# A change to a kernel

A Trainium2 kernel in raw Bass. Each change is traced through the code before it is run; then its result is given, and at the end why.

## The inputs

From the reference program:

~~~python
D_MODEL = 1024
BATCH = 1
SEQ = 512
DEPTH = 2
CHUNK = 64
Q_BLOCK = 128
N_MIXERS = 2
DIFF_HEADS = 8
DIFF_HEAD_DIM = D_MODEL // (2 * DIFF_HEADS)
SB_HEADS = 16
SB_HEAD_DIM = D_MODEL // SB_HEADS
N_GROUPS = 4
EXPERTS_PER_GROUP = 8
N_EXPERTS = N_GROUPS * EXPERTS_PER_GROUP
TOP_K = 2
EXPERT_HIDDEN = D_MODEL // 2
MOE_BLOCK = 128
RMS_EPS = 1e-6
SUBLN_EPS = 1e-5
MEM_LEN = 256
EPS = 1e-6
GLA_HEADS = 4
GLA_DV = 96
GLA_DK = 48
GLA_QK = GLA_HEADS * GLA_DK
GLA_WIDTH = GLA_HEADS * GLA_DV
GLA_GATE_RANK = 16
GLA_TAU = 16.0
GLA_CHUNK = 64
CONV_WIDTH = 256
CONV_K = 3
MLA_HEADS = 6
MLA_NOPE = 64
MLA_ROPE = 32
MLA_V = 64
MLA_Q_RANK = 256
MLA_KV_RANK = 256
MLA_WIDTH = MLA_HEADS * MLA_V
ROPE_BASE = 10000.0
D_MIX = GLA_WIDTH + CONV_WIDTH + MLA_WIDTH
MEM_HEADS = 4
MEM_HEAD_DIM = 128
MEM_INNER = MEM_HEADS * MEM_HEAD_DIM
IN_WIDTH = sum(IN_SPLITS)
_drawn_inputs = setup_inputs
def setup_inputs(seed=0):
    out = dict(first_inputs(seed))
    for name, value in second_inputs(seed + 1).items():
        if name != "x":
            out[name + "_2"] = value
    return out
def setup_inputs(seed=0):
    import zlib
    import numpy as np
    out = dict(_drawn_inputs(seed))
    spreads = {}
    factors = {'norm1_g': 3.373,
     'diff_lambda_k1': 8.0,
     'diff_lambda_q2': 8.0,
     'diff_subln_g': 3.934,
     'router_group_b': 5.185,
     'router_expert_b': 3.932,
     'gla_b_gate_2': 8.0,
     'gla_norm_2': 5.772,
     'mla_q_norm_2': 8.0,
     'mla_kv_norm_2': 8.0,
     'norm_xattn_2': 8.0,
     'norm_mem_2': 8.0,
     'norm_final_2': 2.826}
    for name, (base, spread) in spreads.items():
        noise = np.random.default_rng([zlib.crc32(name.encode()), seed]).standard_normal(out[name].shape)
        drawn = base * np.exp(spread * noise) if base else spread * noise
        out[name] = __import__('jax').numpy.asarray(drawn.astype(out[name].dtype))
    for name, factor in factors.items():
        out[name] = (out[name] * factor).astype(out[name].dtype)
    return out
~~~

## The kernel

This version passes the check below. Parts that the changes do not touch are left out, as marked.

~~~python
import math
from contextlib import ExitStack
import numpy as np
import concourse.bass as bass
from concourse import mybir
F32 = mybir.dt.float32
F32R = mybir.dt.float32r
I32 = mybir.dt.int32
ALU = mybir.AluOpType
ACT = mybir.ActivationFunctionType
AX = mybir.AxisListType.X
P = 128
D = 1024
S = 512
T = S // P
KD = D // P
DEPTH = 2
BANK = 512
BANKS = 8
SLOTS = 4
SLOT = 4096
NEG = -1e30
BIG = float(1 << 20)
DIFF_HEADS = 8
DIFF_LAMBDA_INIT = 0.8 - 0.6 * math.exp(0.0)
SB_HEADS = 16
HD = 64
GROUPS = 4
PER_GROUP = 8
EXPERTS = GROUPS * PER_GROUP
HIDDEN = 512
KH = HIDDEN // P
ROWS = 64
MORE_BLOCKS = 2 * S // ROWS
MAX_BLOCKS = EXPERTS + MORE_BLOCKS
MIN_PAIRS = EXPERTS // 2
MAX_PAIRS = MAX_BLOCKS // 2
TABLE = MAX_BLOCKS + 4
MEM = 256
MT = MEM // P
GH, GDK, GDV, CHUNK = 4, 48, 96, 64
GQK, GV = GH * GDK, GH * GDV
CW = 256
MH, NOPE, ROPE, MV = 6, 64, 32, 64
MQ = NOPE + ROPE
RANK = 256
XH, XD = 4, 128
IN_SPLITS = (GQK, GQK, GV, 16, GV, CW, CW, CW, CW, RANK, RANK, ROPE, MH * MV)
IN_WIDTH = sum(IN_SPLITS)
IN_AT = [sum(IN_SPLITS[:n]) for n in range(len(IN_SPLITS))]
(C_GQ, C_GK, C_GV, C_GLR, C_GGATE, C_CC, C_CB, C_CH, C_CGATE, C_CQ, C_CKV, C_KR, C_MGATE) = IN_AT
WHOLE = IN_WIDTH // BANK
TAIL = IN_WIDTH % BANK
IN_CHUNKS = [(BANK * n, BANK) for n in [4, 5] + list(range(4))]
AFTER_LATENTS, AFTER_TAIL, AFTER_NORM = 1, 2, 3
UNITS = {("qkv", 0): 3 * D // BANK, ("qkv", 1): 3 * D // BANK, ("attn_out", 0): D // BANK,
# ... lines 57 to 93 left out
    def __init__(self, kind, arg, fill, load, turn, residual, scaled, grouped, tiles_before, updates):
        self.kind, self.arg, self.fill, self.load, self.turn, self.residual = kind, arg, fill, load, turn, residual
        self.scaled, self.grouped, self.tiles_before = scaled, grouped, tiles_before
        self.updates = updates
# ... lines 98 to 110 left out
def diff_order():
    order = []
    for what, s in attention_steps(DIFF_HEADS, AHEAD, ()):
        if what == "turned" and s % MOD_EVERY in (MOD_FROM, MOD_FROM + 1) and s // MOD_EVERY < MOD_GROUPS - 1:
            order += [("mod" if s % MOD_EVERY == MOD_FROM else "mod_rest", s // MOD_EVERY + 1)]
        order += [("map0", s), ("map1", s)] if what == "scores" else [(what, s)]
    return order
def diff_fills():
    numbered = [what_s for what_s in diff_order() if what_s[0] != "mod_rest"]
    return {what_s: n for n, what_s in enumerate(numbered)}
# ... lines 121 to 137 left out
def gla_fill(stage, what, h, part=0):
    first = stage.fill + 16
    if what == "update":
        return first + 4 * h + part - (h > 0)
    if what == "scores":
        return first + 4 * h + 2 - (h > 0)
    return first + 4 * h + 6 - 3 * (h == GH - 1)
ROUNDER = 1.5 * 2.0 ** 23
_T0 = 6.28125
_T1 = float(np.float32(np.floor((2 * math.pi - _T0) * 2 ** 20) / 2 ** 20))
TURN = (_T0, _T1, 2 * math.pi - _T0 - _T1)
PI_BELOW = 3.1415925
AHEAD = 2
UNSCALED = ("mix", "xattn")
MOD_CHUNKS = 4
MOD_GROUPS = DEPTH * 6 * D // (MOD_CHUNKS * BANK)
MOD_EVERY = 6
MOD_FROM = 4
N_FIRST = 4
N_MIXER = 7
N_LATE = 2 + 4 + 9
# ... lines 159 to 212 left out
def build_program(nc, x, c, norm1_g, norm2_g, ada_w, ada_b, diff_w_in, diff_w_out,
# ... lines 214 to 220 left out
    TABLE_WIDTH = tables.shape[1]
    plan, last_reader = plan_stages()
    ctx = ExitStack()
    with ctx:
        def sbuf(name, shape, dtype=F32):
            return ctx.enter_context(nc.sbuf_tensor(name, shape, dtype))
        def semaphore(name):
            return ctx.enter_context(nc.semaphore(name))
        def twofold(name, shape):
            with nc.sbuf_tensor(name + "_rounded", [P, math.prod(shape[1:])], F32R) as rounded:
                pass
            return sbuf(name, shape), rounded
        XN, XN_R = twofold("normed_by_token", [P, T, D])
        HT, HT_R = twofold("normed_by_feature", [P, KD, S])
        BIGA, BIGA_R = twofold("projections", [P, T * 3136])
        RING, RING_R = twofold("weight_ring", [P, SLOTS, SLOT])
        X = sbuf("residual", [P, T, D])
        GB = sbuf("gates", [P, 2, D])
        SCR, SCR_R = twofold("scratch", [P, 6144])
        CON = sbuf("constants", [P, TABLE_WIDTH])
        COLS = sbuf("columns", [P, 4, KD])
        GCOL = sbuf("gain_columns", [P, 10, KD])
        PS = ctx.enter_context(nc.psum_tensor("banks", [P, BANKS, BANK], F32))
        QT = BIGA[:, 0:4096].rearrange("p (c s) -> p c s", c=8)
        KT = BIGA[:, 4096:8192].rearrange("p (c s) -> p c s", c=8)
        V = BIGA[:, 8192:12288].rearrange("p (t n) -> p t n", t=T)
        PR = BIGA[:, 0:T * IN_WIDTH].rearrange("p (t n) -> p t n", t=T)
        def const(name):
            a, n = table_at[name]
            return CON[:, a:a + n]
        ident = const("ident")
        ones = const("ones")
        SUMSQ = sbuf("sum_of_squares", [P, 32])
        RSTD = sbuf("reciprocal_rms", [P, 32])
        QUERY_SCALE = RSTD[:, 16:16 + T]
        MX = sbuf("row_max", [P, 4, 2])
        SUM = sbuf("row_sum", [P, 4, 2])
        RCP = sbuf("row_reciprocal", [P, 4, 2])
        LAMV = sbuf("lambda_vectors", [P, 4, HD])
        LAM = sbuf("lambda", [P, 8])
        SUBG = sbuf("subln_gain", [P, 2])
        MODC = sbuf("modulation_columns", [P, 4, KD])
        CCOL = sbuf("condition", [P, 4, KD])
        RW = sbuf("router_weights", [P, KD, GROUPS + EXPERTS])
        RB = sbuf("router_bias", [P, GROUPS + EXPERTS])
        WTS = sbuf("expert_weights", [P, 2, T])
        TABI = sbuf("slot_table", [P, 2, TABLE], I32)
        CTRL = sbuf("block_experts", [1, MAX_BLOCKS + 8], I32)
        ROWS_IN = sbuf("block_rows_in", [P, 1], I32)
        TICK = sbuf("carrier", [P, 1], I32)
        ROWS_OUT = sbuf("block_rows_out", [P, 1], I32)
        ROPES = sbuf("rope_tables", [P, 5, T, ROPE // 2])
        COS, SIN, ANGLE = ROPES[:, 0], ROPES[:, 1], ROPES[:, 2:5]
        CB = ROPES.rearrange("p a t n -> p (a t n)")[:, 0:KD * 32].rearrange("p (k n) -> p k n", k=KD)
        POSI = sbuf("positions", [P, T], I32)
        POSF = sbuf("positions_float", [P, T])
        SIN_T = [ANGLE[:, n] for n in range(3)]
        GW = LAMV[0:32].rearrange("p a n -> p (a n)")[:, 0:GQK]
        GN = RW[:, :, :].rearrange("p k n -> p (k n)")[:, 0:GDV]
        at = table_at["alibi"][0]
        CWT = CON[:, at:at + 3 * CW].rearrange("p (j n) -> p j n", j=3)
        RG = sbuf("rank_gains", [P, 2, 2])
        xn_d = nc.dram_tensor("xn_rows", [S, D], F32, kind="Internal").ap()
        mod_d = nc.dram_tensor("modulation", [DEPTH, 6 * D], F32, kind="Internal").ap()
        y_d = nc.dram_tensor("y_rows", [2 * S, D], F32, kind="Internal").ap()
        memory_d = nc.dram_tensor("memory_keys_values", [DEPTH, P, XH * MEM + MT * XH * XD], F32, kind="Internal").ap()
        bank_full = [semaphore(f"bank_full{n}") for n in range(BANKS)]
        bank_drained = [semaphore(f"bank_drained{n}") for n in range(BANKS)]
        slot_loaded = [semaphore(f"slot_loaded{n}") for n in range(SLOTS)]
        inputs_in = semaphore("inputs_in")
        dve_done = semaphore("dve_done")
        act_done = semaphore("act_done")
        pool_done = semaphore("pool_done")
        def full_wait(eng, n):
            eng.wait_ge(bank_full[n % BANKS], n // BANKS + 1)
        def drained_wait(eng, n):
            eng.wait_ge(bank_drained[n % BANKS], n // BANKS + 1)
        def free_wait(eng, n):
            if n >= BANKS:
                eng.wait_ge(bank_drained[n % BANKS], n // BANKS)
        def loaded_wait(eng, u):
            eng.wait_ge(slot_loaded[u % SLOTS], 16 * (u // SLOTS + 1))
        def bank(n):
            return PS[:, n % BANKS, :]
        def slot(u, width, k=KD):
            return RING[:, u % SLOTS, 0:k * width].rearrange("p (k n) -> p k n", k=k)
        def residual_wait(eng, stage, t=None):
            if stage.residual is None:
                return
            how, n = stage.residual
            tiles = range(T) if t is None else [t]
            if how == "updates":
                eng.wait_ge(residual_written, n - T + 1 + tiles[-1])
            else:
                for tile in tiles:
                    drained_wait(eng, n + 2 * tile)
                    drained_wait(eng, n + 2 * tile + 1)
        residual_written = semaphore("residual_written")
        act_prepared = semaphore("act_prepared")
        dve_prepared = semaphore("dve_prepared")
        sumsq_ready = semaphore("sumsq_ready")
        rstd_ready = semaphore("rstd_ready")
        xn_ready = semaphore("xn_ready")
        chunk_high = semaphore("chunk_high")
        chunk_low = semaphore("chunk_low")
        unit_low = semaphore("unit_low")
        mod_stored = [semaphore(f"mod_stored{n}") for n in range(2)]
        mod_columns_in = semaphore("mod_columns_in")
        mod_gates_in = semaphore("mod_gates_in")
        first_ada_in = [semaphore(f"first_ada_in{n}") for n in range(MOD_CHUNKS)]
        bias_row_in = semaphore("bias_row_in")
        mod_read = semaphore("mod_read")
        squares_ready = semaphore("squares_ready")
        group_sums = semaphore("group_sums")
        group_rstd = semaphore("group_rstd")
        group_normed = semaphore("group_normed")
        negmax_ready = semaphore("negmax_ready")
        diff_exp = semaphore("diff_exp")
        diff_ready = semaphore("diff_ready")
        z_full = semaphore("z_full")
        fail_ready = semaphore("fail_ready")
        chance_ready = semaphore("chance_ready")
        a_ready = semaphore("a_ready")
        fail_padded = semaphore("fail_padded")
        a_turned = semaphore("a_turned")
        a_copied = semaphore("a_copied")
        o_full = semaphore("o_full")
        o_drained = semaphore("o_drained")
        router_in = semaphore("router_in")
        group_shift = semaphore("group_shift")
        even_logits_out = semaphore("even_logits_out")
        group_exp = semaphore("group_exp")
        pair_diff = semaphore("pair_diff")
        pair_exp = semaphore("pair_exp")
        assigned = semaphore("assigned")
        one_hots = semaphore("one_hots")
        blocks_ready = semaphore("blocks_ready")
        xn_stored = semaphore("xn_stored")
        experts_over = semaphore("experts_over")
        expert_banks_over = semaphore("expert_banks_over")
        memory_in = semaphore("memory_in")
        memory_stored = semaphore("memory_stored")
        rows_back = [semaphore(f"rows_back{t}") for t in range(T)]
        weighted = semaphore("weighted")
        gain_in = semaphore("gain_in")
        mixer_in = semaphore("mixer_in")
        tail_split = semaphore("tail_split")
        mixer_up = semaphore("mixer_up")
        soft_in = semaphore("soft_in")
        soft_log = semaphore("soft_log")
        soft_ready = semaphore("soft_ready")
        decays_ready = semaphore("decays_ready")
        decayed = semaphore("decayed")
        pool_cleared = semaphore("pool_cleared")
        state_ready = semaphore("state_ready")
        gate_exp = semaphore("gate_exp")
        gate_reciprocal = semaphore("gate_reciprocal")
        conv_in = semaphore("conv_in")
        mixed = semaphore("mixed")
        angles = semaphore("angles")
        rope_ready = semaphore("rope_ready")
        late_inputs_in = semaphore("late_inputs_in")
        stored = semaphore("stored")
        PARTS = 6
        class Blocks:
            def __init__(self, layer):
                def s(name):
                    return semaphore(f"{name}_{layer}")
# ... lines 389 to 406 left out
        XG = SCR[:, 0:512]
        XGT = SCR[:, 512:1024].rearrange("p (j h s) -> p j h s", j=4, h=2)
        HID = SCR[:, 1024:1280]
        HIDT = SCR[:, 1280:1536].rearrange("p (j h s) -> p j h s", j=2, h=2)
        YB = SCR[:, 1536:2048]
        GE = SCR[:, 2048:2304]
        GR = SCR[:, 2304:2560]
        Y2 = [XN, HT.rearrange("p (t a) n -> p t (a n)", t=T)]
        PART = SLOT // 2
        PART_AT = [RING[:, n // 2, PART * (n % 2):PART * (n % 2 + 1)] for n in range(2 * SLOTS)]
# ... lines 417 to 419 left out
        MOD_ROW = [SCR[:, 4096 + BANK * n:4096 + BANK * (n + 1)] for n in range(2)]
        MOD_BIAS = GB[0:1].rearrange("p a n -> p (a n)")
        MOD_WIDTH = MOD_CHUNKS * BANK
        FIRST_ADA = [buf[:, n:n + SLOT].rearrange("p (k n) -> p k n", k=2) for buf, n in ((BIGA, 0), (BIGA, SLOT), (BIGA, 2 * SLOT), (SCR, 0))]
        MEM_W = [BIGA[:, SLOT * n:SLOT * (n + 1)].rearrange("p (k n) -> p k n", k=KD) for n in range(2)]
        MEMT = BIGA[:, 8192:10240].rearrange("p (t n) -> p t n", t=MT)
        MEM_OUT = BIGA[:, 8192:10240]
        MEM_K = MEM_OUT[:, 0:XH * MEM].rearrange("p (h s) -> p h s", h=XH)
        MEM_V = MEM_OUT[:, XH * MEM:].rearrange("p (t n) -> p t n", t=MT)
        MEMHT = BIGA[:, 10240:12288].rearrange("p (k s) -> p k s", k=KD)
        MEM_AT = 24
        QM = SCR[:, 0:2304].rearrange("p (t h n) -> p t h n", t=T, h=MH)
        KM = SCR[:, 2304:4608].rearrange("p (t h n) -> p t h n", t=T, h=MH)
        VM = SCR[:, 4608:6144].rearrange("p (t h n) -> p t h n", t=T, h=MH)
        XQT = BIGA[:, 0:2048].rearrange("p (h s) -> p h s", h=XH)
        XKT = BIGA[:, 2048:3072].rearrange("p (h s) -> p h s", h=XH)
        XV = BIGA[:, 3072:4096].rearrange("p (t n) -> p t n", t=MT)
        XKV = BIGA[:, 2048:4096]
        def SA(s):
            return SCR[:, 1024 * (s % 3):1024 * (s % 3 + 1)].rearrange("p (m n) -> p m n", m=2)
        def AT(s):
            return SCR[:, 3072 + BANK * (s % 2):3072 + BANK * (s % 2 + 1)]
        def SP1(stage, s):
            return GB.rearrange("p a n -> p (a n)")[:, BANK * (s % 3):BANK * (s % 3 + 1)]
        def AT1(stage, s):
            return HT[:, s % 2, :] if stage.kind == "latent" else SCR[:, BANK * (s % 2):BANK * (s % 2 + 1)]
        def LQT(h):
            return HT[:, 4 + h % 2, :]
        def LKT(h):
            return HT[:, 6 + h % 2, :]
        TAIL_RAW, TAIL_LOW, TAIL_HIGH = (buf[:, 4096 + KD * TAIL * n:4096 + KD * TAIL * (n + 1)].rearrange("p (k n) -> p k n", k=KD)
                                         for buf, n in ((SCR, 0), (SCR_R, 0), (SCR_R, 1)))
        TAIL_BY_FEATURE = SCR[0:TAIL, 4096 + 2 * KD * TAIL:4096 + 2 * KD * TAIL + S]
        LTT = XN[:, 0:2, :].rearrange("p a (b n) -> p (a b) n", b=2)
        LATENT_SQUARES = XN[:, 2:4, :].rearrange("p a (b n) -> p (a b) n", b=4)
        LATENT_AT = 8
        SOFT = SCR[:, 0:768].rearrange("p (t n) -> p t n", t=T)
        QD = SCR[:, 768:1536].rearrange("p (t n) -> p t n", t=T)
        KI = SCR[:, 1536:2304].rearrange("p (t n) -> p t n", t=T)
        KE = SCR[:, 2304:3072].rearrange("p (t n) -> p t n", t=T)
        GLA_SQUARES = SCR[:, 1536:1536 + T * GV]
        GLT = SCR[:, 3072:3584]
        DEC = SCR[:, 3584:3616]
        GQT = HT[:, 0:4, :]
        GKT = HT[:, 4:8, :]
# ... lines 465 to 467 left out
        def GAT(h):
            return SCR[:, 3616 + BANK * (h % 2):3616 + BANK * (h % 2 + 1)].rearrange("p (t n) -> p t n", t=T)
        def GST(h):
            return GB.rearrange("p a n -> p (a n)")[:, 768 * (h % 2):768 * (h % 2 + 1)].rearrange("p (j n) -> p j n", j=8)
        GATES = ((C_GGATE, GV), (C_CGATE, CW), (C_MGATE, MH * MV))
        PIECES = len(GATES) * T * 2
        def gate_piece(n):
            j, t, half = n // (2 * T), n // 2 % T, n % 2
            at, width = GATES[j]
            width //= 2
            first = (GV if j == 1 else 0) + half * width
            return j, t, slice(half * width, (half + 1) * width), PR[:, t, at + half * width:at + (half + 1) * width], XN[:, t, first:first + width]
        def normed_after(stage):
            return T if stage.kind == "otrans" else T * (2 + stage.turn)
        def squares_before(stage):
            return T + 2 * stage.turn + (stage.kind == "gla")
        def soft_base(stage):
            return DIFF_HEADS * T + stage.turn * (MH + XH) * T + (MH * T if stage.kind == "xattn" else 0)
        ROUTE = {}
        at = 0
        for name, dims in (("logits", (T, 36)), ("gmax", (T,)), ("gshift", (T, 4)), ("gexp", (T, 4)), ("gsum", (T,)),
# ... lines 489 to 492 left out
                           ("assign1", (T, 32)), ("assign2", (T, 32)), ("assigned", (T, 32)), ("rank", (T, 32)),
# ... lines 494 to 507 left out
        def RT(name):
            return ROUTE[name]
        OUTS = GROUPS + EXPERTS
        HALF_ROWS = [slice(HD * m, HD * m + OUTS) for m in range(2)]
        def gains(stage):
            which, layer = stage.arg
            if which == "first1":
                return X, T, COLS[:, 1, :], COLS[:, 0, :]
            if which == "first2":
                return X, T, COLS[:, 3, :], COLS[:, 2, :]
            return X, T, GCOL[:, {"mix": 4, "xattn": 6}[which] + layer, :], None
        def lane_columns(stage, k):
            if stage.arg[0] == "first2":
                h, j = divmod(k, KD // 2)
                return slice(BANK * h + j, BANK * (h + 1), KD // 2)
            return slice(k, D, KD)
        def mod_group(g):
            return g // 3, slice(g % 3 * MOD_CHUNKS * BANK, (g % 3 + 1) * MOD_CHUNKS * BANK)
        def ada_rows(g, i):
            layer, cols = mod_group(g)
            return by_row(ada_w[layer], cols.start, cols.stop)[:, 2 * i:2 * i + 2, :]
        def group_stored(eng, g):
            eng.wait_ge(mod_stored[g % 2], 16 * (g // 2 + 1))
        STICK_STEPS = SB_HEADS // 2 * T
        STICK_AHEAD = 3
        LAST_DIAGONAL = const("alibi")
        STICK_PAD = S + 1
        xn_flat = XN.rearrange("p t n -> p (t n)")
        FAIL = [xn_flat[:, 2 * STICK_PAD * n:2 * STICK_PAD * (n + 1)].rearrange("p (m n) -> p m n", m=2) for n in range(3)]
        CHANCE = [SCR[:, 1024 * n:1024 * (n + 1)].rearrange("p (m n) -> p m n", m=2) for n in range(4)]
        A_TURNED = [SCR[:, 4096 + 1024 * n:4096 + 1024 * (n + 1)] for n in range(2)]
        def stick_scores(s):
            return PS[:, 2 * (s % 2):2 * (s % 2) + 2, 0:P * (s % T + 1)]
        STICK_TURNED = PS[:, 4:6, :].rearrange("p b n -> p (b n)")
        def soft_plan(stage):
            if stage.kind == "latent":
                order = attention_steps(MH, AHEAD, ("turn_q", "turn_k"))
                return order, MH, float(MQ) ** -0.5, lambda i: P * (i + 1), MV, GV + CW
            order = attention_steps(XH, AHEAD, ())
            return order, XH, float(XD) ** -0.5, lambda i: MEM, XD, 0
        def scale_of(stage, r, scale):
            return scale if stage.kind == "latent" else QUERY_SCALE[:, r % T:r % T + 1]
        def by_row(w, n0, n1):
            return w[:, n0:n1].rearrange("(p k) n -> p k n", p=P)
        def by_chunk(w, n0, n1):
            return w[:, n0:n1].rearrange("(k p) n -> p k n", p=P)
        def weight_loads(stage):
            loads = whole_loads(stage)
            return [load for unit in loads for load in (unit, None)] if stage.units else loads
# ... lines 557 to 578 left out
        HT_HIGH = SCR_R[:, 0:KD * S].rearrange("p (k s) -> p k s", k=KD)
        HT_LOW = HT_R.rearrange("p (k s) -> p k s", k=KD)
        def unit_width(stage, i):
            return BANK
        def rounded_slot(u, width):
            return RING_R[:, (u % SLOTS) * SLOT:(u % SLOTS) * SLOT + KD * width].rearrange("p (k n) -> p k n", k=KD)
        def product_after(stage, steps=1):
            after = [p for p in plan[plan.index(stage):] if p.kind != "memory"][steps]
            return after if after.units else None
        def stage_of(kind, layer):
            return next(stage for stage in plan if (stage.kind, stage.arg) == (kind, layer))
# ... lines 590 to 592 left out
            def bias_row(g):
                layer, cols = mod_group(g)
                sp.dma_start(MOD_BIAS, ada_b[layer:layer + 1, cols]).then_inc(bias_row_in, 16)
# ... lines 596 to 601 left out
            def load_early(stage, units):
                for i in units:
                    width, k, src = whole_loads(stage)[i]
                    u = stage.load + 2 * i
                    full_wait(sp, last_reader[u - SLOTS])
                    sp.dma_start(slot(u, width, k), src).then_inc(slot_loaded[u % SLOTS], 16)
                    loaded_early.add(u)
            for stage in plan:
                layer = stage.arg
                def modulation_columns(layer, quarters):
                    for q, part in quarters:
                        columns, row = MODC[:, q, :], mod_d[layer, part * D:(part + 1) * D]
                        if q < 2:
                            sp.dma_start(columns, row.rearrange("(p k) -> p k", p=P)).then_inc(mod_columns_in, 16)
                        else:
                            sp.dma_start(columns.rearrange("p (h k) -> p h k", h=2), row.rearrange("(h p k) -> p h k", h=2, p=P)).then_inc(mod_columns_in, 16)
                def modulation_gates(layer):
                    for which, part in enumerate((2, 5)):
                        sp.dma_start(GB[:, which, :], mod_d[layer, part * D:(part + 1) * D].partition_broadcast(P)).then_inc(mod_gates_in, 16)
# ... lines 621 to 706 left out
                    def expert_parts(e):
                        e = e if isinstance(e, int) else bass.ds(e, 1)
                        if isinstance(e, int):
                            e = slice(e, e + 1)
                        gate, up = (w[layer, e].rearrange("a (h p k) n -> h p (a k) n", h=2, p=P) for w in (expert_w_gate, expert_w_up))
                        down = expert_w_down[layer, e].rearrange("a (h p k) n -> h p (a k) n", h=2, p=P)
                        return gate[0], gate[1], up[0], up[1], down[0], down[1]
                    def part_at(slot_of, k):
                        return PART_AT[slot_of].rearrange("p (k n) -> p k n", k=k)
# ... lines 716 to 739 left out
        def _(pe):
            def fill_done(last, n):
                last.then_inc(bank_full[n % BANKS], 1)
            pe.wait_ge(inputs_in, 16 * N_FIRST)
            for stage in plan:
# ... lines 745 to 747 left out
                def mod_bias(n, g):
                    pe.wait_ge(bias_row_in, 16 * (g + 1))
                    for m in range(MOD_CHUNKS):
                        pe.matmul(bank(n)[32 * m:32 * (m + 1), :], ones[0:1, 0:32], MOD_BIAS[:, m * BANK:(m + 1) * BANK], start=True, stop=False, skip_group_check=True)
                def mod_unit(n, i, w):
                    for k in range(2):
                        for m in range(MOD_CHUNKS):
                            last = pe.matmul(bank(n)[32 * m:32 * (m + 1), :], CB[:, 2 * i + k, :], w[:, k, m * BANK:(m + 1) * BANK],
                                             start=False, stop=i == MOD_CHUNKS - 1 and k == 1, skip_group_check=True)
                    return last
                def logit_products(route, m):
                    n = route.fill
                    if m == 0:
                        free_wait(pe, n)
                        pe.wait_ge(router_in, 96 * (route.arg + 1))
                    for k in (2 * m, 2 * m + 1):
                        drained_wait(pe, n - KD + k)
                    for k in (2 * m, 2 * m + 1):
                        last = pe.matmul(bank(n)[HALF_ROWS[k % 2], :], RW[:, k, :], HT[:, k, :], start=m == 0, stop=m == KD // 2 - 1, skip_group_check=True)
                    return last
# ... lines 768 to 789 left out
                def unit_ready(i):
                    loaded_wait(pe, u0 + 2 * i + 1)
                    pe.wait_ge(unit_low, stage.units_before + i + 1)
                    return rounded_slot(u0 + 2 * i + 1, unit_width(stage, i)), rounded_slot(u0 + 2 * i, unit_width(stage, i))
                def chunk_ready(k):
                    pe.wait_ge(chunk_high, stage.splits_before + k + 1)
                    pe.wait_ge(chunk_low, stage.splits_before + k + 1)
                def split_fill(n, out_ap, left, right):
                    free_wait(pe, n)
                    for k in range(KD):
                        if n == f0:
                            chunk_ready(k)
                        (left_high, left_low), (right_high, right_low) = left(k), right(k)
                        pe.matmul(out_ap, left_high, right_high, start=k == 0, stop=False)
                        pe.matmul(out_ap, left_low, right_high, start=False, stop=False)
                        last = pe.matmul(out_ap, left_high, right_low, start=False, stop=k == KD - 1)
                    fill_done(last, n)
# ... lines 807 to 879 left out
                if stage.kind == "stick":
                    for n in range(f0 - BANKS, f0):
                        drained_wait(pe, n)
                    for r in range(STICK_STEPS + STICK_AHEAD + 1):
# ... lines 884 to 901 left out
                        if s >= 0:
# ... lines 903 to 906 left out
                            for kt in range(i + 1):
                                for m in range(2):
                                    last = pe.matmul(PS[HD * m:HD * (m + 1), 6 + c % 2, i * P:(i + 1) * P], V[:, kt, (2 * c + m) * HD:(2 * c + m + 1) * HD],
                                                     A_TURNED[s % 2][:, (2 * kt + m) * P:(2 * kt + m + 1) * P], start=kt == 0, stop=kt == i, skip_group_check=True)
                            last.then_inc(o_full, 1)
                if stage.kind in ("otrans", "mtrans", "xtrans"):
# ... lines 913 to 952 left out
                if stage.kind == "route":
# ... lines 954 to 958 left out
                    for t in range(T):
                        last = pe.matmul(bank(f0 + 1)[:, t * OUTS:(t + 1) * OUTS], RT("by_feature")[rows, t * P:(t + 1) * P], const("both_halves")[rows, :], start=True, stop=True)
                    fill_done(last, f0 + 1)
                    free_wait(pe, f0 + 2)
                    pe.wait_ge(assigned, layer + 1)
                    a = RT("assigned")
                    for t in range(T):
                        for j in range(t + 1):
                            pe.matmul(bank(f0 + 2)[:, t * EXPERTS:(t + 1) * EXPERTS], const("before") if j == t else ones, a[:, j, :], start=j == 0, stop=j == t)
                    for t in range(T):
                        last = pe.matmul(bank(f0 + 2)[:, T * EXPERTS:(T + 1) * EXPERTS], ones, a[:, t, :], start=t == 0, stop=t == T - 1)
# ... lines 970 to 985 left out
                if stage.kind == "experts":
                    s = blocks[layer]
                    def rows_by_feature():
                        for j in range(4):
                            last = pe.transpose(PS[:, 0, j * P:(j + 1) * P], XG[:, j::4], ident)
                        last.then_inc(s.rows_turned, 1)
# ... lines 992 to 997 left out
                    with pe.Fori(0, n_pairs) as b:
                        for i in range(2):
                            pe.wait_ge(s.rows_ready, 2 * b + (i + 1))
                            for n in range(4):
# ... lines 1002 to 1004 left out
                                for j in range(4):
                                    for half in range(2):
                                        last = pe.matmul(PS[ROWS * half:ROWS * (half + 1), 1 + n // 2, 0:HIDDEN // 2], XGT[:, j, h, :],
                                                         w[:, j, HIDDEN // 2 * half:HIDDEN // 2 * (half + 1)],
                                                         start=h == 0 and j == 0, stop=h == 1 and j == 3, skip_group_check=True)
                                last.then_inc(s.used, 1)
                            pe.wait_ge(s.gathered, 32 * b + (16 * i + 32))
# ... lines 1012 to 1018 left out
                            for h in range(2):
                                w = PART_AT[PARTS * i + 4 + h].rearrange("p (k n) -> p k n", k=2)
                                pe.wait_ge(s.loaded[PARTS * i + 4 + h], 16 * b + 16)
                                for j in range(2):
                                    for half in range(2):
                                        last = pe.matmul(PS[ROWS * half:ROWS * (half + 1), 4, :], HIDT[:, j, h, :], w[:, j, BANK * half:BANK * (half + 1)],
                                                         start=h == 0 and j == 0, stop=h == 1 and j == 1, skip_group_check=True)
                                last.then_inc(s.used, 1)
                    pe.wait_ge(expert_banks_over, 2 * (layer + 1))
# ... lines 1028 to 1070 left out
                if stage.kind in ("latent", "xattn"):
# ... lines 1072 to 1080 left out
                    for (what, s), n in made.items():
# ... lines 1082 to 1087 left out
                        if what == "scores":
                            L = span(i)
# ... lines 1090 to 1188 left out
        def _(act):
            own = [0]
            def settle(instruction):
                own[0] += 1
                instruction.then_inc(act_done, 1)
                act.wait_ge(act_done, own[0])
            def drained(instruction, n):
                instruction.then_inc(bank_drained[n % BANKS], 1)
            def unit_high(stage, i):
                if i == stage.units:
                    return
                u, width = stage.load + 2 * i, unit_width(stage, i)
                loaded_wait(act, u)
                if u + 1 >= SLOTS:
                    full_wait(act, last_reader[u + 1 - SLOTS])
                act.copy(rounded_slot(u + 1, width), slot(u, width)).then_inc(slot_loaded[(u + 1) % SLOTS], 16)
# ... lines 1205 to 1222 left out
            for stage in plan:
# ... lines 1224 to 1227 left out
                def squares(stage):
                    for t in range(T):
                        residual_wait(act, stage, t)
                        last = act.activation(XN[:, t, :], X[:, t, :], ACT.Square, accum_out=SUMSQ[:, t:t + 1])
                    last.then_inc(sumsq_ready, 1)
                def memory_out():
                    before = [p for p in plan[:plan.index(stage)] if p.kind == "xkv"][-1]
                    for t in range(MT):
                        n = before.fill + XH + t
                        full_wait(act, n)
                        drained(act.copy(MEM_V[:, t, :], bank(n)), n)
                    for n in range(before.fill, before.fill + XH + MT):
                        drained_wait(act, n)
                    act.dma_start(memory_d[before.arg], MEM_OUT).then_inc(memory_stored, 16)
                if stage.kind == "memory":
                    act.wait_ge(memory_in, 48 * (layer + 1))
# ... lines 1244 to 1286 left out
                if stage.kind == "diff":
                    made = {what_s: f0 + n for what_s, n in diff_fills().items()}
                    steps = DIFF_HEADS * T
                    for r in range(steps + AHEAD + 1):
# ... lines 1291 to 1297 left out
                        if r < steps:
                            L = P * (r % T + 1)
# ... lines 1300 to 1309 left out
                if stage.kind == "stick":
                    for r in range(STICK_STEPS + STICK_AHEAD + 2):
                        if r < STICK_STEPS:
                            L = P * (r % T + 1)
# ... lines 1314 to 1323 left out
                        if 0 <= s < STICK_STEPS:
                            L = 2 * P * (s % T + 1)
# ... lines 1326 to 1389 left out
                if stage.kind == "combine":
# ... lines 1391 to 1399 left out
                    for j in range(XH):
                        full_wait(act, before.fill + j)
                        drained(act.copy(MEM_K[:, j, :], bank(before.fill + j)[:, 0:MEM]), before.fill + j)
                if stage.kind == "project":
# ... lines 1404 to 1443 left out
                    def turned_q(r):
                        if stage.kind == "latent" and r % T == 0 and r < steps:
                            nq = made["turn_q", r]
                            full_wait(act, nq)
                            if r >= 2 * T:
                                full_wait(act, made["scores", r - T - 1])
                            drained(act.copy(LQT(r // T)[0:MQ, :], bank(nq)[0:MQ, :]), nq)
# ... lines 1451 to 1507 left out
        def _(pool):
            own = [0]
            def settle(instruction):
                own[0] += 1
                instruction.then_inc(pool_done, 1)
                pool.wait_ge(pool_done, own[0])
            def rstd(n, width, eps, ready, at=0):
                settle(pool.tensor_scalar(RSTD[:, at:at + n], SUMSQ[:, at:at + n], 1.0 / width, eps, ALU.mult, ALU.add))
                pool.tensor_tensor(RSTD[:, at:at + n], RSTD[:, at:at + n], const("minus_half")[:, 0:n], ALU.pow).then_inc(ready, 1)
            def silu_piece(stage, n):
                j, t, cols, gate, room = gate_piece(n)
                pool.wait_ge(gate_reciprocal, PIECES * stage.turn + n + 1)
                settle(pool.tensor_tensor(gate, gate, room, ALU.mult))
                if j == 0:
                    by_head = gate.rearrange("p (h n) -> p h n", h=GH // 2)
                    settle(pool.tensor_tensor(by_head, by_head, GN[:, :].unsqueeze(1).to_broadcast([P, GH // 2, GDV]), ALU.mult))
                if j == 1:
                    settle(pool.tensor_tensor(gate, gate, PR[:, t, C_CB + cols.start:C_CB + cols.stop], ALU.mult))
            def store_group(g):
                layer, cols = mod_group(g)
                pool.dma_start(mod_d[layer, cols].rearrange("(j n) -> j n", j=MOD_CHUNKS), MOD_ROW[g % 2][0:P:32, :]).then_inc(mod_stored[g % 2], 16)
            pool.wait_ge(inputs_in, 16 * N_FIRST)
            for stage in plan:
# ... lines 1531 to 1569 left out
                if stage.kind == "experts":
# ... lines 1571 to 1574 left out
                    def gather(rows=ROWS_IN[:, 0:1]):
                        pool.indirect_dma_start(out=XG, out_offset=None, in_=xn_halves, in_offset=bass.IndirectOffsetOnAxis(ap=rows, axis=0),
                                                bounds_check=2 * S - 1, oob_is_err=False).then_inc(s.gathered, 16)
                    pool.wait_ge(blocks_ready, layer + 1)
                    gather(TABI[:, 0, 0:1])
# ... lines 1580 to 1588 left out
                    with pool.Fori(0, n_pairs) as b:
                        for i in range(2):
# ... lines 1591 to 1604 left out
                            pool.indirect_dma_start(out=y_halves, out_offset=bass.IndirectOffsetOnAxis(ap=ROWS_OUT[:, 0:1], axis=0), in_=YB, in_offset=None,
                                                    bounds_check=4 * S - 1, oob_is_err=False).then_inc(s.scattered, 16)
                    pool.wait_ge(s.scattered, 32 * n_pairs + 16)
                    pool.wait_ge(s.gathered, 32 * n_pairs + 32)
# ... lines 1609 to 1611 left out
        def _(dve):
            own = [0]
            def settle(instruction):
                own[0] += 1
                instruction.then_inc(dve_done, 1)
                dve.wait_ge(dve_done, own[0])
            def drained(instruction, n):
                instruction.then_inc(bank_drained[n % BANKS], 1)
            def unit_low_half(stage, i):
                if i == stage.units:
                    return
                u, width = stage.load + 2 * i, unit_width(stage, i)
                loaded_wait(dve, u + 1)
                dve.tensor_tensor(rounded_slot(u, width), slot(u, width), rounded_slot(u + 1, width).bitcast(F32), ALU.subtract).then_inc(unit_low, 1)
            def chunk_low_half(product, k):
                dve.wait_ge(chunk_high, product.splits_before + k + 1)
                dve.tensor_tensor(HT_LOW[:, k, :], HT[:, k, :], HT_HIGH[:, k, :].bitcast(F32), ALU.subtract).then_inc(chunk_low, 1)
# ... lines 1629 to 1632 left out
            settle(dve.tensor_tensor(CCOL[:, 2, :], CCOL[:, 3, :], CCOL[:, 0, :], ALU.mult))
            dve.tensor_copy(CB, CCOL[:, 2, :].unsqueeze(2).to_broadcast([P, KD, 32])).then_inc(dve_prepared, 1)
            for stage in plan:
                f0, layer = stage.fill, stage.arg
                def shift_and_gain(layer, q):
                    dve.tensor_copy(COLS[:, q, :], MODC[:, q, :])
                    return dve.scalar_tensor_tensor(COLS[:, q + 1, :], MODC[:, q + 1, :], 1.0, GCOL[:, q + layer, :], ALU.add, ALU.mult)
# ... lines 1640 to 1702 left out
                if stage.kind == "diff":
# ... lines 1704 to 1708 left out
                    for r in range(steps + 1):
# ... lines 1710 to 1717 left out
                        if r < steps:
# ... lines 1719 to 1726 left out
                            for m in range(2):
                                drained_wait(dve, made[f"map{m}", r])
                            dve.tensor_reduce(MX[:, r % 3, :], SA(r)[:, :, 0:L], AX, ALU.max, negate=True).then_inc(negmax_ready, 1)
                        s = r - 1
                        if s >= 0:
                            L = P * (s % T + 1)
# ... lines 1733 to 1740 left out
                if stage.kind == "stick":
# ... lines 1742 to 1746 left out
                    for s in range(STICK_STEPS):
                        L = P * (s % T + 1)
# ... lines 1749 to 1756 left out
                if stage.kind == "otrans":
# ... lines 1758 to 1763 left out
                    for t in range(T):
                        o = XN[:, t, :].rearrange("p (h n) -> p h n", h=DIFF_HEADS)
                        r = RSTD[:, t * DIFF_HEADS:(t + 1) * DIFF_HEADS].unsqueeze(2).to_broadcast([P, DIFF_HEADS, P])
                        dve.tensor_tensor(o, o, r, ALU.mult).then_inc(group_normed, 1)
                if stage.kind in ("otrans", "mtrans", "xtrans"):
# ... lines 1769 to 1798 left out
                if stage.kind == "route":
                    def over(name, n, inner=None):
                        v = RT(name).unsqueeze(2)
                        return v.to_broadcast([P, T, n])
                    def first_of(values, top, hot, mark, n):
                        rev = const("rev")[:, 0:n].unsqueeze(1).to_broadcast([P, T, n])
                        settle(dve.tensor_tensor(RT(hot[0]), values, over(top, n), ALU.is_ge))
                        settle(dve.tensor_tensor(RT(hot[0]), RT(hot[0]), rev, ALU.mult))
                        settle(dve.reduce_max(RT(mark), RT(hot[0]), AX))
                        settle(dve.tensor_tensor(RT(hot[1]), RT(hot[0]), over(mark, n), ALU.is_equal))
# ... lines 1809 to 1811 left out
                    logits = RT("logits")
                    drained(dve.tensor_tensor(logits, bank(f0 + 1)[:, 0:T * 36].rearrange("p (t n) -> p t n", t=T), RB[:, :].unsqueeze(1).to_broadcast([P, T, 36]), ALU.add), f0 + 1)
                    drained_wait(dve, f0 + 1)
                    group_logits = logits[:, :, 0:GROUPS]
# ... lines 1816 to 1818 left out
                    settle(dve.tensor_tensor(RT("masked"), logits[:, :, GROUPS:].rearrange("p t (g e) -> p t g e", g=GROUPS),
                                             RT("group").unsqueeze(3).to_broadcast([P, T, GROUPS, PER_GROUP]), ALU.mult))
                    settle(dve.reduce_sum(RT("elogits"), RT("masked").rearrange("p t g e -> p t e g"), AX))
                    settle(dve.reduce_max(RT("top1"), RT("elogits"), AX))
# ... lines 1823 to 1826 left out
                    dve.tensor_tensor(RT("gap"), RT("top2"), RT("top1"), ALU.subtract).then_inc(pair_diff, 1)
                    for name, hot in (("assign1", "hot1"), ("assign2", "hot2")):
                        settle(dve.tensor_tensor(RT(name).rearrange("p t (g e) -> p t g e", g=GROUPS),
                                                 RT("group").unsqueeze(3).to_broadcast([P, T, GROUPS, PER_GROUP]),
                                                 RT(hot).unsqueeze(2).to_broadcast([P, T, GROUPS, PER_GROUP]), ALU.mult))
                    dve.tensor_tensor(RT("assigned"), RT("assign1"), RT("assign2"), ALU.add).then_inc(assigned, 1)
                    dve.wait_ge(group_exp, layer + 1)
# ... lines 1834 to 1840 left out
                    full_wait(dve, f0 + 2)
                    dve.tensor_copy(RT("rank"), bank(f0 + 2)[:, 0:T * EXPERTS].rearrange("p (t n) -> p t n", t=T))
                    drained(dve.tensor_copy(RT("count"), bank(f0 + 2)[:, T * EXPERTS:(T + 1) * EXPERTS]), f0 + 2)
                    drained_wait(dve, f0 + 2)
                    def whole_blocks(to, rows):
                        settle(dve.tensor_scalar(to, rows, 1.0 / ROWS, (1 - ROWS) / (2.0 * ROWS), ALU.mult, ALU.add))
                        settle(dve.tensor_scalar_add(to, to, ROUNDER))
                        settle(dve.tensor_scalar_add(to, to, -ROUNDER))
                    settle(dve.tensor_scalar_add(RT("nblocks"), RT("count"), -1.0))
                    whole_blocks(RT("nblocks"), RT("nblocks"))
                    settle(dve.tensor_scalar_max(RT("nblocks"), RT("nblocks"), 0.0))
                    settle(dve.tensor_tensor_scan(RT("upto"), ones[:, 0:EXPERTS], RT("nblocks"), 0.0, ALU.mult, ALU.add))
                    settle(dve.tensor_tensor(RT("first"), RT("upto"), RT("nblocks"), ALU.subtract))
                    settle(dve.scalar_tensor_tensor(RT("first"), RT("first"), EXPERTS - 1.0, const("iota")[:, 0:EXPERTS], ALU.add, ALU.subtract))
                    whole_blocks(RT("over"), RT("rank"))
                    settle(dve.scalar_tensor_tensor(RT("place"), RT("over"), -float(ROWS), RT("rank"), ALU.mult, ALU.add))
                    settle(dve.tensor_tensor(RT("blockof"), RT("over"), RT("first").unsqueeze(1).to_broadcast([P, T, EXPERTS]), ALU.add))
                    settle(dve.scalar_tensor_tensor(RT("blockof"), RT("over"), 0.5, RT("blockof"), ALU.is_gt, ALU.mult))
                    settle(dve.tensor_tensor(RT("blockof"), RT("blockof"), const("iota")[:, 0:EXPERTS].unsqueeze(1).to_broadcast([P, T, EXPERTS]), ALU.add))
                    for j in range(2):
                        for of, value in (("places_of", "place"), ("blocks_of", "blockof")):
                            settle(dve.tensor_tensor(RT("picked"), RT(f"assign{j + 1}"), RT(value), ALU.mult))
                            settle(dve.reduce_sum(RT(of)[:, j, :], RT("picked"), AX))
                    for t in range(T):
                        for j in range(2):
                            dve.tensor_scalar(RT("places")[:, 2 * t + j, :].rearrange("p (h s) -> p h s", h=2), const("iota").unsqueeze(1).to_broadcast([P, 2, ROWS]),
                                              RT("places_of")[:, j, t:t + 1], None, ALU.is_equal)
                            last = dve.tensor_scalar(RT("blocks")[:, 2 * t + j, :], const("iota")[:, 0:TABLE], RT("blocks_of")[:, j, t:t + 1],
                                                     const("row_id")[:, 2 * t + j:2 * t + j + 1], ALU.is_equal, ALU.mult)
                    last.then_inc(one_hots, 1)
                    upto, past, pairs = RT("upto")[0:1, :], RT("past")[0:1], RT("pairs")[0:1, :]
                    settle(dve.tensor_tensor(past, upto.unsqueeze(1).to_broadcast([1, MORE_BLOCKS, EXPERTS]),
                                             const("iota")[0:1, 0:MORE_BLOCKS].unsqueeze(2).to_broadcast([1, MORE_BLOCKS, EXPERTS]), ALU.is_le))
                    settle(dve.reduce_sum(RT("expert")[0:1, :], past, AX))
                    settle(dve.tensor_scalar_min(RT("expert")[0:1, :], RT("expert")[0:1, :], float(EXPERTS - 1)))
                    dve.tensor_copy(CTRL[0:1, 1:1 + EXPERTS], const("iota")[0:1, 0:EXPERTS])
                    dve.tensor_copy(CTRL[0:1, 1 + EXPERTS:1 + MAX_BLOCKS], RT("expert")[0:1, :])
                    settle(dve.tensor_scalar(pairs, upto[:, EXPERTS - 1:EXPERTS], 0.5, MIN_PAIRS + 0.25, ALU.mult, ALU.add))
                    settle(dve.tensor_scalar_add(pairs, pairs, ROUNDER))
                    settle(dve.tensor_scalar_add(pairs, pairs, -ROUNDER))
# ... lines 1881 to 1889 left out
                    settle(dve.tensor_tensor(RT("source"), RT("source"), RT("target"), ALU.add))
                    half = const("second_half").to_broadcast([P, TABLE])
                    dve.scalar_tensor_tensor(TABI[:, 0, :], RT("source"), 2.0, half, ALU.mult, ALU.add)
                    dve.scalar_tensor_tensor(TABI[:, 1, :], RT("target"), 2.0, half, ALU.mult, ALU.add).then_inc(blocks_ready, 1)
# ... lines 1894 to 1928 left out
                def rotate(dst1, dst2, x1, x2, cos, sin, tmp):
                    for out_ap, a, table in ((tmp[0], x1, cos), (tmp[1], x2, sin), (tmp[2], x2, cos), (tmp[3], x1, sin)):
                        last = dve.tensor_tensor(out_ap, a, table, ALU.mult)
                    settle(last)
                    settle(dve.tensor_tensor(dst1, tmp[0], tmp[1], ALU.subtract))
                    return dve.tensor_tensor(dst2, tmp[2], tmp[3], ALU.add)
# ... lines 1935 to 1983 left out
                if stage.kind == "latent_up":
                    gb = GB.rearrange("p a n -> p (a n)")
                    tmp = [gb[:, m * 96:(m + 1) * 96].rearrange("p (h n) -> p h n", h=MH) for m in range(4)]
                    full_wait(dve, f0)
                    dve.tensor_copy(KM[:, :, :, NOPE:], PR[:, :, C_KR:C_KR + ROPE].unsqueeze(2).to_broadcast([P, T, MH, ROPE])).then_inc(mixer_up, 1)
                    for t in range(T):
                        for j in range(2):
# ... lines 1991 to 2008 left out
                    def turned_k(r):
                        if stage.kind == "latent" and r % T == 0 and r < steps:
                            nk = made["turn_k", r]
                            full_wait(dve, nk)
                            if r >= 2 * T:
                                full_wait(dve, made["scores", r - T - 1])
                            drained(dve.tensor_copy(LKT(r // T)[0:MQ, :], bank(nk)[0:MQ, :]), nk)
# ... lines 2016 to 2116 left out
_INPUTS = ["x", "c", "norm1_g", "norm2_g", "ada_w", "ada_b", "diff_w_in", "diff_w_out", "diff_lambda_q1", "diff_lambda_k1",
# ... lines 2118 to 2122 left out
def kernel(**inputs):
# ... lines 2124 to 2129 left out
    for name, a in given.items():
        arrays[f"in_{name}"] = a
        args[name] = nc.dram_tensor(f"in_{name}", a.shape, mybir.dt.from_np(a.dtype), kind="ExternalInput").ap()
    out = nc.dram_tensor("out_0", (1, S, D), F32, kind="ExternalOutput").ap()
# ... lines 2134 to 2137 left out
~~~

## The check

Each version is built for the chip and then run in the instruction-level simulator with its race detector on. The run must end, and the outputs must be finite and agree with the reference within bounds. A version can fail by a data race, a semaphore race, a deadlock, NaN or inf, wrong values, a read of memory that it has not written, or a refusal by the build. The simulator fills memory that was never written with NaN and refuses most reads of bytes that still belong to an earlier tile. The race detector takes semaphore waits and drains, with what follows from them, as order. Queue order serves between TensorE's matmuls and transposes, except in the row-tile case below; on another engine it does not order a compute instruction's write after an earlier compute instruction's read, whatever the distance. It also counts as data races, when nothing orders them, two engines on one PSUM bank and 32-partition quadrant, reads included; two matmuls from different row tiles of one tiling mode into one bank and quadrant; and two Pool instructions in which different Q7 cores both read or both write the same 16 partitions, the cores being counted from each operand's start partition. A wait on an engine's compute instruction covers its earlier compute instructions. Most reads of SBUF or PSUM bytes last written under another tensor's name are refused, padding included.

## Change 1, to the kernel above

~~~diff
--- before.py
+++ after.py
@@ -959,14 +959,15 @@
                     for t in range(T):
                         last = pe.matmul(bank(f0 + 1)[:, t * OUTS:(t + 1) * OUTS], RT("by_feature")[rows, t * P:(t + 1) * P], const("both_halves")[rows, :], start=True, stop=True)
                     fill_done(last, f0 + 1)
+                    ranks = bank(f0 + 2)[:, 0:(T + 1) * EXPERTS]
                     free_wait(pe, f0 + 2)
                     pe.wait_ge(assigned, layer + 1)
                     a = RT("assigned")
                     for t in range(T):
-                        for j in range(t + 1):
-                            pe.matmul(bank(f0 + 2)[:, t * EXPERTS:(t + 1) * EXPERTS], const("before") if j == t else ones, a[:, j, :], start=j == 0, stop=j == t)
-                    for t in range(T):
-                        last = pe.matmul(bank(f0 + 2)[:, T * EXPERTS:(T + 1) * EXPERTS], ones, a[:, t, :], start=t == 0, stop=t == T - 1)
+                        later = ranks[:, (t + 1) * EXPERTS:].rearrange("p (t n) -> p t n", n=EXPERTS)
+                        pe.matmul(later, ones, a[:, t, :].unsqueeze(1).to_broadcast([P, T - t, EXPERTS]), start=t == 0, stop=t == T - 1, skip_group_check=True)
+                    pe.matmul(ranks[:, 0:EXPERTS], const("before"), a[:, 0, :], start=True, stop=True, skip_group_check=True)
+                    last = pe.matmul(ranks[:, EXPERTS:T * EXPERTS], const("before"), a[:, 1:, :].rearrange("p t n -> p (t n)"), start=False, stop=True, skip_group_check=True)
                     fill_done(last, f0 + 2)
                     pe.wait_ge(xn_ready, stage.tiles_before - T)
                     for m in range(KD // 2):
~~~

### Trace

1. The diff has one hunk, in the TensorE "route" stage.
- It adds the view `ranks = bank(f0 + 2)[:, 0:(T + 1) * EXPERTS]`: 160 fp32 columns of one PSUM bank, on 128 partitions.
- The triangular loop and the count loop give way to four `ones` matmuls into `later`, each with a broadcast moving operand.
- Two `const("before")` matmuls follow: one into `ranks[:, 0:32]` with `start=True`, one into `ranks[:, 32:128]` with `start=False`.
- The semaphores are `free_wait(pe, f0 + 2)`, `assigned` and `fill_done(last, f0 + 2)`, all unchanged.

2. What the old code produced, with T = 4 and EXPERTS = 32. Block t (columns 32t to 32t+32) held the sum over j < t of ones·a_j, plus before·a_t. Block 4 (columns 128 to 160) held the sum of ones·a_t over all t, which is the count. Each group began with `start=j == 0` (the count group with `start=t == 0`) and ended before the next one began, so no open group lost its bits.

3. The new `ones` loop by hand.
- t=0: `later` is columns 32 to 160, 4 blocks, moving operand [128, 4, 32], `start=True`. It clears the bank's bits, writes ones·a_0 and sets the bits on columns 32 to 160.
- t=1: columns 64 to 160, [128, 3, 32], accumulates.
- t=2: columns 96 to 160, [128, 2, 32], accumulates.
- t=3: columns 128 to 160, [128, 1, 32], accumulates.

Block t (t = 1 to 3) now holds the sum over j < t of ones·a_j, and block 4 holds the full count. The block count T − t matches the output width on every trip.

4. Are the new operands legal? The output stays inside one 2 KiB bank (160 ≤ 512 columns), is contiguous and fp32. The moving operand keeps its partitions on dim 0. Its step-0 middle dim is an element step along the partition. The largest moving size is 128 columns. `a[:, 1:, :].rearrange("p t n -> p (t n)")` gives 96 elements from the ROUTE entry `("assigned", (T, 32))`, and they match `ranks[:, 32:128]`. The lines that build the ROUTE views are left out. The Trainium skill does not say whether a zero step on TensorE's moving operand is refused, so a small chance of a build refusal stays open.

5. Who writes `a`? `dve.tensor_tensor(RT("assigned"), RT("assign1"), RT("assign2"), ALU.add).then_inc(assigned, 1)` writes all four tiles, and `pe.wait_ge(assigned, layer + 1)` precedes every new read. The bank is freed by `free_wait(pe, f0 + 2)`. All six matmuls use the full 128 rows, so there is one row tile and queue order serves between them. `last` is the final matmul, so `full_wait(dve, f0 + 2)` covers the earlier five. No wait went with the removed loops.

6. Does `pe.matmul(ranks[:, 0:EXPERTS], const("before"), a[:, 0, :], start=True, ...)` touch only columns 0 to 32? The Trainium skill, "PSUM — Partial Sum Buffer", states that a `first_mm` matmul clears the written-bits, not the data, of the whole 2 KiB bank on every quadrant it writes. This output spans 128 partitions, so all four quadrants are cleared. Afterwards the bits are set on columns 0 to 32 only. Columns 32 to 160 keep their sums, with the bits clear.

7. The last matmul writes columns 32 to 128 with `start=False`. The same page states that such a matmul overwrites where the bit is clear, with no error raised. Block t (t = 1 to 3) becomes before·a_t alone, and the counts from earlier token tiles are lost. Block 0 is right. Block 4 is not rewritten and still holds the right count. `skip_group_check=True` is set on every new matmul, and the simulator follows the written-bits.

8. The effect downstream. `RT("rank")` copies columns 0 to 128, so tokens of tiles 1 to 3 get a rank counted within their own tile. With 1024 assignments over 32 experts, a tile sends about 8 tokens to an average expert. The first token of expert e in each of the four tiles gets the same rank, hence the same `place` and `blockof`. The one-hots `places` and `blocks`, weighted by `row_id`, then collide on one slot. `nblocks` and `pairs` come from the intact count, so the loop trip counts are right and no hang follows.

9. What do the collisions give? The table products and lines 1881 to 1889 are left out. The printed lines show that distinct tokens share a slot, so the `source` and `target` entries cannot name each token's row. The gather and scatter carry `bounds_check` with `oob_is_err=False`, so an index past the end is not an error. Rows of `y_d` belonging to collided tokens then receive no scatter. `pool.wait_ge(s.scattered, 32 * n_pairs + 16)` counts one increment beyond the loop's 32 per pair. The DMA behind it is not printed, so whether `y_d` is filled beforehand is not shown. If it is not filled, the combine stage takes in never-written rows, which read as NaN.

10. Weighing. The certain fault, on every schedule, is the overwrite of step 7: the ranks are wrong for three of four tiles and the expert outputs reach the wrong tokens. Unwritten `y_d` rows turning into NaN or an unwritten read is possible but rests on unprinted lines, as does a repeated scatter index. The forecast is failure by wrong values, with NaN as the next most likely form.

Verdict before the run: it gives wrong values (chance of passing: 3 in 100).

### Result

The version produced NaN or inf.

~~~text
NonfiniteError: y_rows has 116736 nan elements, 89.0625%
~~~

## Trying a fix

Step 7, prepared by step 6, found the fault: `start=True` on `ranks[:, 0:EXPERTS]` makes the last matmul overwrite. Step 9 gives the symptom: unscattered `y_rows` entries stay NaN. The message's 116736 elements equal 114 rows of D = 1024, out of 128 rows at 89.0625%.

~~~diff
--- before.py
+++ after.py
@@ -967,5 +967,5 @@
                         later = ranks[:, (t + 1) * EXPERTS:].rearrange("p (t n) -> p t n", n=EXPERTS)
                         pe.matmul(later, ones, a[:, t, :].unsqueeze(1).to_broadcast([P, T - t, EXPERTS]), start=t == 0, stop=t == T - 1, skip_group_check=True)
-                    pe.matmul(ranks[:, 0:EXPERTS], const("before"), a[:, 0, :], start=True, stop=True, skip_group_check=True)
+                    pe.matmul(ranks[:, 0:EXPERTS], const("before"), a[:, 0, :], start=False, stop=True, skip_group_check=True)
                     last = pe.matmul(ranks[:, EXPERTS:T * EXPERTS], const("before"), a[:, 1:, :].rearrange("p t n -> p (t n)"), start=False, stop=True, skip_group_check=True)
                     fill_done(last, f0 + 2)
~~~

The `t == 0` matmul clears the bits of the whole bank and sets them on columns 32 to 160 only. With `start=False`, block 0 is overwritten on clear bits, and columns 32 to 128 then accumulate on set bits. Every rank becomes exact and distinct, so the scatter covers all rows. The operands already built and ran. The small remaining risk is a second fault hidden behind the NaN. Chance of passing: 95 in 100.

The patched version passed the check.

The pass confirms that the second clearing was the fault; the NaN is gone. The patch cures it, adds no wait and gives up no part of the change; the printed lines show no second place to mend. "Every rank becomes exact and distinct" is too wide: ranks are distinct only among the tokens assigned to one expert. That "the scatter covers all rows" rests on left-out table lines. The patched version was not run on a chip.

## Why change 1 failed

The Trainium skill, "PSUM — Partial Sum Buffer", gives the rule: `start=True` clears the written-bits of the whole bank on the quadrants written, whatever columns it names, and a later `start=False` matmul adds only where the bit is set. The original kernel also set `start=j == 0` repeatedly in that bank, but each group finished before the next began.

By that page's trn2 measurements, a chip overwrites likewise with no error, so tokens would be misrouted there too (not run); only the NaN form is the simulator's.

The trace in hindsight. Steps 6 to 8 found the cause, and their counts hold. Step 10 chose the wrong form: "Unwritten `y_d` rows turning into NaN or an unwritten read is possible but rests on unprinted lines". That reversed the burden. `y_d` is declared `kind="Internal"`, its only writer in the printed lines is likely the scatter through `ROWS_OUT` (the line that makes `y_halves` is left out), and the check fills unwritten memory with NaN. Wrong but finite values needed an unprinted fill of `y_d`; NaN needed none.

Step 9 had already said that collided rows "receive no scatter", then left open that the extra 16 in `32 * n_pairs + 16` might be a fill, with nothing printed to support it. With about 8 tokens per expert in each of four tiles (step 8), most slots collide, so NaN was the form to rank first.

The trace named no second fault, and the runs show none. Step 4's doubt about the zero-step operand did not materialise: the patched version keeps the broadcast and passes, though it was not run on a chip.

To carry over. When matmul groups are merged in one PSUM bank, check that no `start=True` on the same quadrants falls between a partial sum and a later `start=False` matmul that should add to it. When the damaged values are indices for a scatter into a buffer with no other printed writer, expect unwritten rows and NaN before finite wrong values.
